# A change to a kernel

A Trainium2 kernel in Tile. Each change is traced through the code before it is run; then its result is given, and at the end why.

## The reference

~~~python
import jax
import jax.numpy as jnp
from jax import lax
import numpy as np
D_MODEL = 1024
BATCH = 1
SEQ = 2048
DEPTH = 1
CHUNK = 64
HEAD_DIM = 64
D_RWKV = 512
D_ATT = 512
D_MIX = D_RWKV + D_ATT
N_RWKV_HEADS = D_RWKV // HEAD_DIM
N_ATT_HEADS = D_ATT // HEAD_DIM
LORA_W = 64
LORA_A = 64
N_LEFT_CHUNKS = 8
BAND = (N_LEFT_CHUNKS + 1) * CHUNK
REL_CLIP = 128
N_REL = CHUNK + REL_CLIP
RMS_EPS = 1e-6
GN_EPS = 64e-5
D_SHIFT = 4 * D_RWKV + LORA_W + LORA_A
D_IN = D_SHIFT + 4 * D_ATT
kernel_name = 'hybrid_rwkv7_chunkattn_adaln_trunk'
def rms_norm(x, g):
    x32 = x.astype(jnp.float32)
    y = x32 * lax.rsqrt(jnp.mean(x32 * x32, axis=-1, keepdims=True) + RMS_EPS)
    return y.astype(x.dtype) * g
def token_shift(p, mu):
    prev = jnp.pad(p, ((0, 0), (1, 0), (0, 0)))[:, :-1]
    return p + mu * (prev - p)
def rwkv7_step(state, inp):
    r_t, w_t, k_t, v_t, a_t, b_t = inp
    sa = jnp.einsum('bhij,bhj->bhi', state, a_t)
    state = state * w_t[:, :, None, :] + sa[..., None] * b_t[:, :, None, :] + v_t[..., None] * k_t[:, :, None, :]
    y = jnp.einsum('bhij,bhj->bhi', state, r_t)
    return state, y
def rwkv7_mix(ps, w0, w2, a0, a2, k_k, k_a, r_k, lnx_g, lnx_b):
    b_, s_, _ = ps.shape
    f32 = jnp.float32
    r, k, v, g, wd, ad = jnp.split(ps, [D_RWKV, 2 * D_RWKV, 3 * D_RWKV, 4 * D_RWKV, 4 * D_RWKV + LORA_W], axis=-1)
    w_log = -jax.nn.softplus(-(w0 + jnp.tanh(wd) @ w2).astype(f32)) - 0.5
    decay = jnp.exp(-jnp.exp(w_log))
    a = jax.nn.sigmoid((a0 + ad @ a2).astype(f32))
    heads = lambda t: t.astype(f32).reshape(b_, s_, N_RWKV_HEADS, HEAD_DIM)
    r, k, v, decay, a = heads(r), heads(k), heads(v), heads(decay), heads(a)
    kk = k * k_k.astype(f32).reshape(N_RWKV_HEADS, HEAD_DIM)
    kk = kk / jnp.maximum(jnp.sqrt(jnp.sum(kk * kk, axis=-1, keepdims=True)), 1e-12)
    k = k * (1.0 + (a - 1.0) * k_a.astype(f32).reshape(N_RWKV_HEADS, HEAD_DIM))
    seq_first = lambda t: jnp.moveaxis(t, 1, 0)
    state0 = jnp.zeros((b_, N_RWKV_HEADS, HEAD_DIM, HEAD_DIM), f32)
    _, y = lax.scan(rwkv7_step, state0, (seq_first(r), seq_first(decay), seq_first(k), seq_first(v), seq_first(-kk), seq_first(kk * a)))
    y = jnp.moveaxis(y, 0, 1)
    mean = jnp.mean(y, axis=-1, keepdims=True)
    yc = y - mean
    y = yc * lax.rsqrt(jnp.mean(yc * yc, axis=-1, keepdims=True) + GN_EPS)
    y = y.reshape(b_, s_, D_RWKV) * lnx_g.astype(f32) + lnx_b.astype(f32)
    bonus = jnp.sum(r * k * r_k.astype(f32), axis=-1, keepdims=True) * v
    y = y + bonus.reshape(b_, s_, D_RWKV)
    return y.astype(ps.dtype), g
def chunk_band_attention(q, k, v, q_g, k_g, rel_bias):
    b_, s_, _ = q.shape
    nc = s_ // CHUNK
    pad = N_LEFT_CHUNKS * CHUNK
    def heads(t):
        return t.reshape(b_, s_, N_ATT_HEADS, HEAD_DIM).transpose(0, 2, 1, 3)
    q = heads(rms_norm(q.reshape(b_, s_, N_ATT_HEADS, HEAD_DIM), q_g).reshape(b_, s_, D_ATT))
    k = heads(rms_norm(k.reshape(b_, s_, N_ATT_HEADS, HEAD_DIM), k_g).reshape(b_, s_, D_ATT))
    v = heads(v)
    qc = q.reshape(b_, N_ATT_HEADS, nc, CHUNK, HEAD_DIM)
    def band(t):
        tp = jnp.pad(t, ((0, 0), (0, 0), (pad, 0), (0, 0))).reshape(b_, N_ATT_HEADS, nc + N_LEFT_CHUNKS, CHUNK, HEAD_DIM)
        return jnp.concatenate([tp[:, :, i:i + nc] for i in range(N_LEFT_CHUNKS + 1)], axis=3)
    kb, vb = band(k), band(v)
    s = jnp.einsum('bhnqd,bhnkd->bhnqk', qc, kb).astype(jnp.float32) * (HEAD_DIM ** -0.5)
    dist = jnp.arange(CHUNK)[:, None] + pad - jnp.arange(BAND)[None, :]
    rel_idx = jnp.clip(dist, -(CHUNK - 1), REL_CLIP) + (CHUNK - 1)
    bias = rel_bias[:, rel_idx].astype(jnp.float32)
    valid = (jnp.arange(nc)[:, None] * CHUNK + jnp.arange(BAND)[None, :] - pad) >= 0
    s = s + bias[None, :, None]
    s = jnp.where(valid[None, None, :, None, :], s, -1e30)
    p = jax.nn.softmax(s, axis=-1).astype(v.dtype)
    o = jnp.einsum('bhnqk,bhnkd->bhnqd', p, vb)
    return o.reshape(b_, N_ATT_HEADS, s_, HEAD_DIM).transpose(0, 2, 1, 3).reshape(b_, s_, D_ATT)
def setup_inputs(seed: int = 0) -> dict:
    key = jax.random.key(seed)
    ks = jax.random.split(key, 22)
    n = lambda i, shape: jax.random.normal(ks[i], shape, jnp.float32)
    L = DEPTH
    return {
        'x': n(0, (BATCH, SEQ, D_MODEL)),
        'c': n(1, (BATCH, D_MODEL)),
        'norm_g': 1.0 + 0.1 * n(2, (L, D_MODEL)),
        'w_ada': n(3, (L, D_MODEL, 3 * D_MODEL)) * (0.5 * D_MODEL ** -0.5),
        'b_ada': 0.02 * n(4, (L, 3 * D_MODEL)),
        'w_in': n(5, (L, D_MODEL, D_IN)) * (D_MODEL ** -0.5),
        'mu_shift': jax.random.uniform(ks[6], (L, D_SHIFT), jnp.float32),
        'w0': -1.0 + 0.5 * n(7, (L, D_RWKV)),
        'w2': n(8, (L, LORA_W, D_RWKV)) * (0.5 * LORA_W ** -0.5),
        'a0': 0.5 * n(9, (L, D_RWKV)),
        'a2': n(10, (L, LORA_A, D_RWKV)) * (0.5 * LORA_A ** -0.5),
        'k_k': 0.85 + 0.05 * n(11, (L, D_RWKV)),
        'k_a': 1.0 + 0.05 * n(12, (L, D_RWKV)),
        'r_k': 0.1 * n(13, (L, N_RWKV_HEADS, HEAD_DIM)),
        'lnx_g': 1.0 + 0.1 * n(14, (L, D_RWKV)),
        'lnx_b': 0.02 * n(15, (L, D_RWKV)),
        'q_norm_g': 1.0 + 0.1 * n(16, (L, HEAD_DIM)),
        'k_norm_g': 1.0 + 0.1 * n(17, (L, HEAD_DIM)),
        'rel_bias': 0.5 * n(18, (L, N_ATT_HEADS, N_REL)),
        'w_out': n(19, (L, D_MIX, D_MODEL)) * (D_MIX ** -0.5),
    }
def reference(x, c, norm_g, w_ada, b_ada, w_in, mu_shift, w0, w2, a0, a2, k_k, k_a, r_k, lnx_g, lnx_b, q_norm_g, k_norm_g, rel_bias, w_out):
    c_act = jax.nn.silu(c)
    for l in range(DEPTH):
        mod = c_act @ w_ada[l] + b_ada[l]
        shift, scale, gate = jnp.split(mod, 3, axis=-1)
        h = rms_norm(x, norm_g[l]) * (1.0 + scale[:, None, :]) + shift[:, None, :]
        proj = h @ w_in[l]
        ps = token_shift(proj[..., :D_SHIFT], mu_shift[l])
        pa = proj[..., D_SHIFT:]
        y_r, g_r = rwkv7_mix(ps, w0[l], w2[l], a0[l], a2[l], k_k[l], k_a[l], r_k[l], lnx_g[l], lnx_b[l])
        q, ka, va, g_a = jnp.split(pa, 4, axis=-1)
        y_a = chunk_band_attention(q, ka, va, q_norm_g[l], k_norm_g[l], rel_bias[l])
        y = jnp.concatenate([y_r * jax.nn.silu(g_r), y_a * jax.nn.silu(g_a)], axis=-1)
        x = x + gate[:, None, :] * (y @ w_out[l])
    return x
_drawn_inputs = setup_inputs
def setup_inputs(seed=0):
    import zlib
    import numpy as np
    out = dict(_drawn_inputs(seed))
    spreads = {}
    factors = {'b_ada': 4.614,
     'w2': 5.488,
     'k_k': 40.344,
     'k_a': 7.012,
     'lnx_g': 5.127,
     'lnx_b': 27.27,
     'q_norm_g': 8.0,
     'k_norm_g': 8.0,
     'rel_bias': 8.0}
    for name, (base, spread) in spreads.items():
        noise = np.random.default_rng([zlib.crc32(name.encode()), seed]).standard_normal(out[name].shape)
        drawn = base * np.exp(spread * noise) if base else spread * noise
        out[name] = jnp.asarray(drawn.astype(out[name].dtype))
    for name, factor in factors.items():
        out[name] = (out[name] * factor).astype(out[name].dtype)
    return out
~~~

## The kernel

This version passes the check below. Parts that the changes do not touch are left out, as marked.

~~~python
import math
from contextlib import ExitStack, nullcontext
import numpy as np
import concourse.bass as bass
import concourse.tile as tile
from concourse import mybir
F32 = mybir.dt.float32
F32R = mybir.dt.float32r
BF16 = mybir.dt.bfloat16
AF = mybir.ActivationFunctionType
ALU = mybir.AluOpType
AX = mybir.AxisListType
PSUM = bass.MemoryType.PSUM
DRAM = bass.MemoryType.DRAM
# ... lines 15 to 20 stand in the diff
NP = 4
TA = 512
TR = 256
NCB = TR // 64
C0 = math.exp(-0.5)
BIG = 1e30
SC = {}
_o = 0
for _n, _w in [("ng", 8), ("bada", 24), ("mu", 17), ("w0", 4), ("a0", 4), ("kk", 4), ("ka", 4),
               ("rk", 4), ("lg", 4), ("lb", 4), ("qg", 1), ("kg", 1), ("rbc", 8), ("c", 8)]:
    SC[_n] = (_o, _o + _w)
    _o += _w
NSC = _o
PN = 3
I0, I1 = 0.02, 0.3
HB = 2
# ... lines 37 to 47 stand in the diff
NCP = CS["ma"][0]
def consts():
    c = np.zeros((P, NCS), np.float32)
    a = lambda n: c[:, CS[n][0]:CS[n][1]]
    a("ident")[:] = np.eye(P)
    s = np.arange(P)[:, None] % 64
    t = np.arange(P)[None, :]
    a("mq")[:] = np.where(t < 64, s <= t, s < t - 64)
# ... lines 56 to 61 stand in the diff
    return c
def body(tc, nc, x, xT, wi, wadaT, wadaG, wo, sc, cst, bx, w2, a2, cb, eyes, outT):
    ctx = ExitStack()
    with ctx:
        pool = lambda name, st=ctx, **k: st.enter_context(tc.tile_pool(name=name, **k))
        cp = pool("cp", bufs=1)
        dp = pool("dp", bufs=1, space=DRAM)
        wx = pool("wx", bufs=2)
        psp = pool("psp", bufs=2, space=PSUM)
        y_d = dp.tile([NP, P, S], F32, name="y_d")
        ar_d = dp.tile([NP, P, 2 * S], F32, name="ar_d")
        kb_d = dp.tile([NP, P, 2 * S], F32, name="kb_d")
        bv_d = dp.tile([NP, P, S], F32, name="bv_d")
        v_d = dp.tile([NP, P, S], F32, name="v_d")
        sg_d = dp.tile([NP, P, S], F32, name="sg_d")
        sct = cp.tile([P, NSC], F32, name="sct")
        nc.sync.dma_start(out=sct, in_=sc)
        cs = cp.tile([P, NCP], F32, name="cs")
        nc.sync.dma_start(out=cs, in_=cst[:, 0:NCP])
        col = lambda n, i: sct[:, SC[n][0] + i:SC[n][0] + i + 1]
        cols = lambda n: sct[:, SC[n][0]:SC[n][1]]
        C = lambda n: cs[:, CS[n][0]:CS[n][1]]
        ident = C("ident")
# ... lines 85 to 90 left out
        nhalf = cp.tile([P, 16], F32, name="nhalf")
        nc.gpsimd.memset(nhalf, -0.5)
        one = cp.tile([P, 1], F32, name="one")
        nc.gpsimd.memset(one, 1.0)
        def sub(eng, out, full, hi):
            eng.tensor_tensor(out=out, in0=full, in1=hi.bitcast(F32), op=ALU.subtract)
        ld1 = [None]
        def split_half(src, q):
            return split(src[:, q * 512:(q + 1) * 512])
        def split(src):
            raw = wx.tile([P, 512], F32, name="raw", tag="raw", bufs=3)
            ld1[0] = nc.sync.dma_start(out=(raw if len(src.shape) == 2 else raw.rearrange("p (a b) -> p a b", b=src.shape[2])), in_=src)
            hi = wx.tile([P, 512], F32R, name="whi", tag="whi", bufs=3)
            nc.scalar.copy(out=hi, in_=raw)
            lo = wx.tile([P, 512], F32R, name="wlo", tag="wlo", bufs=3)
            sub(nc.gpsimd, lo, raw, hi)
            return hi, lo
        def gemm_k(ps, w, h, k, kw, first, last):
            (wh, wl), (hh, hl) = w, h
            f = slice(kw * P, kw * P + P)
            nc.tensor.matmul(ps, lhsT=wh[:, f], rhs=hh[:, k, :], start=first, stop=False)
            nc.tensor.matmul(ps, lhsT=wh[:, f], rhs=hl[:, k, :], start=False, stop=False)
            nc.tensor.matmul(ps, lhsT=wl[:, f], rhs=hh[:, k, :], start=False, stop=last)
        def gemm(ps, src, h):
            ws = [split_half(src, q) for q in range(2)]
            for k in range(KT):
                gemm_k(ps, ws[k // 4], h, k, k % 4, k == 0, k == KT - 1)
        modv = cp.tile([P, 24], F32, name="modv")
        wcall = cp.tile([P, NP, S // 64], F32, name="wcall")
        def mod_part(wp, sil, ms):
            for m in ms:
                w = wp.tile([P, D], F32, name="wada", bufs=7)
                nc.sync.dma_start(out=w, in_=wadaT[m])
                nc.vector.tensor_tensor_reduce(out=w, in0=w, in1=sil, scale=1.0, scalar=0.0, op0=ALU.mult, op1=ALU.add,
# ... lines 125 to 132 stand in the diff
    xa_d = dp.tile([KT, P, S], F32, name="xa_d")
    yr_d = dp.tile([NP, P, S], F32, name="yr_d")
    rq = pool("rq", e["ctx"], bufs=1, side="right", reuse_waits="tile")
    NB = S // TR
    l_d = dp.tile([NB, NCB * 2 * 8, 32, 32], F32, name="l_d")
    xt_d = dp.tile([NB, NCB * 2 * 8, 32, 32], F32, name="xt_d")
    blk_st = {}
    late = [None]
    def home(b, first):
        return late[0] if b % 3 == 2 else first
    def load2(name, src, b):
        o = home(b, ra).tile([P, NP, NCB, 2, 64], F32, name=f"{name}{b % 3}", bufs=1)
        nc.sync.dma_start(out=o.rearrange("p k a b c -> p k (a b c)"),
                          in_=src[:, :, 2 * b * TR:2 * (b + 1) * TR].rearrange("k p t -> p k t"))
        return o
    def diag(b, q, blk):
        o = 64 - 64 * q + 32 * blk
        g = blk_st[b]["g"].rearrange("p c (k q) t -> p q (c k) t", q=2)
        return g[o:o + 32, q, :, 64 + 32 * blk:96 + 32 * blk]
    def dview(d, b, q, blk):
        return d[b].rearrange("(k q h) s t -> k q s h t", k=2, q=2)[blk, q]
    def prefetch(b):
        blk_st[b] = dict(ar=load2("ar", ar_d, b), kb=load2("kb", kb_d, b))
    def qchunk(b, c, psa):
        s_ = blk_st[b]
        ar, kb = s_["ar"], s_["kb"]
        if c == 0:
            s_["g"] = home(b, rq).tile([P, NCB, 8, P], F32, name=f"g{b % 3}", bufs=1)
        g = s_["g"]
        pqs = [psa("ps_q").rearrange("p (a b) -> p a b", b=P) for _ in range(2)]
        with tc.manual_schedule(engines=PE_ONLY):
            for i in range(4):
                for q in range(2):
                    hr = slice(64 * q, 64 * q + 64)
                    nc.tensor.matmul(pqs[q][:, i, :], lhsT=kb[hr, i, c, :, :].rearrange("p a b -> p (a b)"),
                                     rhs=ar[hr, i, c, :, :], start=(i == 0), stop=(i == 3))
        for q in range(2):
            nc.vector.tensor_tensor(out=g[:, c, q::2, :], in0=pqs[q], in1=C("mq").unsqueeze(1).broadcast_to([P, 4, P]), op=ALU.mult)
        if c == NCB - 1:
            for blk in range(2):
                for q in range(2):
                    nc.sync.dma_start(out=dview(l_d, b, q, blk), in_=diag(b, q, blk))
    def qmat(b, psa):
        prefetch(b)
        for c in range(NCB):
            qchunk(b, c, psa)
            yield
    def inv(b):
        lt = rq.tile([P, 32, 32], F32, name="lt", bufs=1)
        xt = rq.tile([P, 16, 32], F32, name="xtt", bufs=1)
        nc.sync.dma_start(out=xt.rearrange("p a b -> p (a b)"), in_=eyes)
# ... lines 184 to 189 stand in the diff
            nc.vector.tensor_tensor(out=pv_, in0=xt[:, 0:nj, s].unsqueeze(2).broadcast_to([P, nj, nt]),
                                    in1=lt[:, s, s + 1:32].unsqueeze(1).broadcast_to([P, nj, nt]), op=ALU.mult)
            nc.vector.tensor_tensor(out=xt[:, 0:nj, s + 1:32], in0=xt[:, 0:nj, s + 1:32], in1=pv_, op=ALU.add)
            yield
        for q in range(2):
            nc.sync.dma_start(out=xt_d[b, :, q::2, :], in_=xt[64 * q:64 * q + 64])
# ... lines 196 to 225 stand in the diff
def run(*items):
    N = 60
    done = [0] * len(items)
    for i in range(1, N + 1):
        for j, (g, n, f0, f1) in enumerate(items):
            want = int(n * min(1.0, max(0.0, (i / N - f0) / (f1 - f0))) + 1e-6)
            while done[j] < want:
                next(g, None)
                done[j] += 1
def drain(g):
    for _ in g:
        pass
def phase_a(tc, nc, e):
    x, xT, wi, bx, cst, cb, wadaG, w2, a2 = (e[k] for k in ("x", "xT", "wi", "bx", "cst", "cb", "wadaG", "w2", "a2"))
    C, col, cols, ident, derived = (e[k] for k in ("C", "col", "cols", "ident", "derived"))
    g1, modv, wcall, nhalf, psp, wx, pool, one = (e[k] for k in ("g1", "modv", "wcall", "nhalf", "psp", "wx", "pool", "one"))
    y_d, ar_d, kb_d, bv_d, v_d, sg_d = (e[k] for k in ("y_d", "ar_d", "kb_d", "bv_d", "v_d", "sg_d"))
    gemm, gemm_k, split, mod_part, sub, ld1 = (e[k] for k in ("gemm", "gemm_k", "split", "mod_part", "sub", "ld1"))
    st = ExitStack()
    with st:
        ap = pool("ap", st, bufs=1)
        ps_t = pool("ps_t", st, bufs=3, space=PSUM)
# ... lines 248 to 256 left out
        def TT(o, i0, i1, eng=nc.vector):
            eng.tensor_tensor(out=o, in0=i0, in1=i1, op=ALU.mult)
        def TS(eng, o, i, a, b):
            eng.tensor_scalar(out=o, in0=i, scalar1=a, scalar2=b, op0=ALU.mult, op1=ALU.add)
        c8 = lambda t: t.rearrange("p (c t) -> p c t", t=64)
        def bcast_t(name, rb):
            pr = pst(name)
            for i in range(4):
                nc.tensor.transpose(pr[:, i * P:(i + 1) * P], rb[:, i * P:(i + 1) * P], ident)
            return pr
        def load_x(b):
            ss = ap.tile([P, 8], F32, name="ss", bufs=2)
            for i in range(8):
                xt = ap.tile([P, 512], F32, name="xt", tag="xt", bufs=2)
# ... lines 271 to 275 left out
        def load_x0():
# ... lines 277 to 286 left out
            ps = pst("ps_ss")
# ... lines 288 to 338 left out
        first = [psp.tile([P, 512], F32, name=f"ps_first{i}", tag="pj") for i in range(2)] + [pst("ps_first2"), pst("ps_first3")]
# ... lines 340 to 371 left out
        for src in (w2, a2):
# ... lines 373 to 376 left out
            hi, lo = (ap.tile([P, 512], F32R, name=f"lw{len(lws)}{i}") for i in range(2))
# ... lines 378 to 383 left out
        bones = ap.tile([P, P], F32R, name="bonesr")
# ... lines 385 to 391 left out
        ma, mb = mab[:, 0:384], mab[:, 384:640]
# ... lines 393 to 397 left out
                nc.tensor.matmul(sm[o, j:j + 2], lhsT=sq[:, i * 64:(i + 1) * 64], rhs=C("bo2"), start=True, stop=True)
# ... lines 399 to 401 left out
        def proj(b, p, h, hold):
# ... lines 403 to 409 left out
            def gm(j):
                if b + p == 0:
                    return first[j]
                ps = psp.tile([P, 512], F32, name="ps_qkvg", tag="pj")
                gemm(ps, wi[17 + 4 * j + p], h)
                return ps
            for j in range(2):
                ps = gm(j)
# ... lines 418 to 426 left out
            ps = gm(2)
# ... lines 428 to 430 left out
            rq = ap.tile([P, 16], F32, name="rq", bufs=2)
# ... lines 432 to 438 left out
            ps = gm(3)
# ... lines 440 to 475 left out
        def attn(b, p, hold):
# ... lines 477 to 488 left out
            for u in range(2):
# ... lines 490 to 493 left out
                for hh_ in range(2):
                    for v in range(2):
# ... lines 496 to 516 left out
                        for lo in range(0, nk, 3):
                            hi = min(nk, lo + 3)
# ... lines 519 to 538 left out
                for h2 in range(2):
                    hr = slice(64 * h2, 64 * h2 + 64)
# ... lines 541 to 547 left out
        def shift(b, ft, h, out):
            ps = psp.tile([P, 512], F32, name="ps_r", tag="pj")
# ... lines 550 to 558 left out
        def rproj(b, p, h):
            tsl = slice(b * TA, b * TA + TA)
            tsl2 = slice(2 * b * TA, 2 * b * TA + 2 * TA)
            if p == 0:
                lo = W("lora")
# ... lines 564 to 566 left out
                for q in range(2):
                    hr = slice(64 * q, 64 * q + 64)
                    hi = lor[0][q][0:64]
# ... lines 570 to 597 left out
            nc.vector.tensor_tensor_scan(sig, C("scan"), sig, 0.0, ALU.mult, ALU.add)
# ... lines 599 to 622 left out
            for q in range(2):
                hr = slice(64 * q, 64 * q + 64)
# ... lines 625 to 635 left out
            pb = psm("ps_b")
            for i in range(2):
                nc.tensor.matmul(pb, lhsT=bones, rhs=rks[i], start=(i == 0), stop=(i == 1))
            bv = r1
# ... lines 640 to 645 left out
        def gate():
# ... lines 647 to 650 left out
            for hf in range(2):
                acc = W("gacc")
                for k in range(KT):
                    w = wx.tile([P, 512], F32, name="raw", tag="raw", bufs=3)
# ... lines 655 to 659 left out
                    if k % 2 == 1:
                        yield
                ps = pst("ps_gate")
                for m in range(4):
                    nc.tensor.matmul(ps[:, m:m + 1], lhsT=acc[:, m * P:(m + 1) * P], rhs=one, start=True, stop=True)
                o = 16 + 4 * hf
                nc.vector.tensor_tensor(out=modv[:, o:o + 4], in0=ps[:, 0:4], in1=cols("bada")[:, o:o + 4], op=ALU.add)
                yield
        nblk = S // TA
        std = [(f"p{p} r{p}", "-1" if p == 0 else str(p - 1)) for p in range(NP)]
        prev = None
        for b in range(nblk):
            h = h0 if b == 0 else build_h(b, rb_next)
            holds = [[] for _ in range(NP)]
            jobs = {f"p{p}": (proj(b, p, h, holds[p]), 4) for p in range(NP)}
            jobs.update({f"r{p}": (rproj(b, p, h), 9) for p in range(NP)})
            att = {str(p): attn(b, p, holds[p]) for p in range(NP)}
            att["-1"] = prev
            for u, (gj, aj) in enumerate(std if b + 1 < nblk else LAST):
                if b + 1 == nblk and aj == "3":
                    kst.close()
                    ra = pool("ra", e["ctx"], bufs=1, side="right", reuse_waits="tile")
                if u == 1 and b + 1 < nblk:
                    with (tc.issue_after(ld1[0].ins) if b == 0 else nullcontext()):
                        rb_next = load_x(b + 1)
                gj = [jobs[n] for n in gj.split()]
                aj = [att[n] for n in aj.split() if att[n] is not None]
                g, a = seq(*(t[0] for t in gj)), seq(*aj)
                gt = gate() if (b, u) == GU else iter(())
                run((g, sum(t[1] for t in gj) + EX, 0, 1), (a, 8 * len(aj), F0, F1), (gt, 10, G0, G1))
                drain(gt)
                drain(a)
                drain(g)
            prev = att[str(NP - 1)]
            if b + 1 < nblk:
                for _ in range(NPRE):
                    next(prev)
        late = [jobs[n] for n in LATE.split()]
        ast.close()
# ... lines 699 to 713 stand in the diff
    st = ExitStack()
    with st:
        rp = pool("rp", st, bufs=1, reuse_waits="tile")
        q_["late"][0] = rp
        ps_m = pool("ps_mr", st, bufs=2, space=PSUM, reuse_waits="tile")
# ... lines 719 to 729 stand in the diff
            b, c = divmod(n, NCB)
            s_ = blk_st[b]
            return s_["ar"][:, :, c], s_["kb"][:, :, c], s_["g"][:, c]
        def state_keys(n):
            kb = of(n)[1]
            pk = psm("ps_kt")
            for p in range(NP):
                nc.tensor.transpose(pk[:, p * P:(p + 1) * P], kb[:, p].rearrange("p a b -> p (a b)"), ident)
# ... lines 738 to 765 stand in the diff
                a = 64 - 64 * q
                nc.scalar.copy(out=t1s[n][a + 32:a + 64], in_=pms[q][a + 32:a + 64])
        def merge2(n):
            g = of(n)[2]
            pms = [psm(f"ps_mh{q}")[:, 0:128].rearrange("p (a b) -> p a b", b=32) for q in range(2)]
            for i in range(4):
                for q in range(2):
                    a = 64 - 64 * q
                    nc.tensor.matmul(pms[q][a:a + 32, i, :], lhsT=t1s[n][a + 32:a + 64, i, :], rhs=g[a + 32:a + 64, 2 * i + q, 96:128],
                                     start=(i == 0), stop=(i == 3))
            for q in range(2):
                a = 64 - 64 * q
                nc.scalar.copy(out=g[a:a + 32, q::2, 96:128], in_=pms[q][a:a + 32])
        def from_values(n):
            g = of(n)[2]
            pys[n] = [ps_y.tile([P, NP, 64], F32, name=f"ps_py{q}", tag=f"y{q}") for q in range(2)]
            for i in range(NP):
                for q, (hr, ho) in enumerate(HALVES):
# ... lines 784 to 795 stand in the diff
            pus = [ps_u.tile([P, NP, 64], F32, name=f"ps_u{q}", tag="u") for q in range(2)]
# ... lines 797 to 813 stand in the diff
            yr = slice(64 * (n % 2), 64 * (n % 2) + 64)
            for i in range(NP):
                for q, (hr, _) in enumerate(HALVES):
                    nc.tensor.matmul(pys[n][q][hr, i, :], lhsT=ar[hr, i, 0, :], rhs=z[hr, i, :], start=(i == 0), stop=False)
            for i in range(NP):
                for q, (hr, _) in enumerate(HALVES):
                    nc.tensor.matmul(pys[n][q][hr, i, :], lhsT=g[:, 2 * i + q, 0:64], rhs=uvs[n][:, 2 * i + q, :],
# ... lines 821 to 943 stand in the diff
    fm = lambda v: v.reshape(-1, P).T
    x = f["x"][0]
    wt = lambda w: w.reshape(KT, P, -1, P).transpose(2, 1, 0, 3).reshape(-1, P, D)
    rb = f["rel_bias"][0]
    dup = lambda v: np.concatenate([v, v])[:, None]
    parts = {
        "ng": fm(f["norm_g"][0]), "bada": fm(f["b_ada"][0]), "mu": fm(f["mu_shift"][0]), "w0": fm(f["w0"][0]),
        "a0": fm(f["a0"][0]), "kk": fm(f["k_k"][0]), "ka": fm(f["k_a"][0]), "rk": fm(f["r_k"][0].reshape(-1)),
        "lg": fm(f["lnx_g"][0]), "lb": fm(f["lnx_b"][0]), "qg": dup(f["q_norm_g"][0]), "kg": dup(f["k_norm_g"][0]),
        "c": fm(f["c"][0]), "rbc": np.broadcast_to(rb[:, 191], (P, 8)),
    }
    dist = 128 + np.arange(P)[:, None] - np.arange(256)[None, :]
    idx = np.clip(dist, -63, 128) + 63
    return {
        "x": x.reshape(16, P, D), "xT": x.T.reshape(KT, P, S), "wi": wt(f["w_in"][0]), "wadaT": f["w_ada"][0].T.reshape(24, P, D)[:16], "wadaG": f["w_ada"][0][:, 2 * D:].reshape(KT, P, D),
        "wo": wt(f["w_out"][0]), "sc": np.concatenate([parts[n] for n in SC], axis=1), "cst": consts(),
        "cb": np.broadcast_to(f["c"][0], (P, D)), "bx": rb[:, idx].transpose(1, 0, 2), "w2": f["w2"][0], "a2": f["a2"][0],
        "eyes": np.repeat(np.eye(32, dtype=np.float32).reshape(16, 2, 32).transpose(1, 0, 2).reshape(2, 512), 64, axis=0),
    }
def kernel(**inputs):
    import concourse.bacc as bacc
    from concourse.bass_utils import run_bass_kernel_spmd as run
    nc = bacc.Bacc("TRN2", target_bir_lowering=False, num_devices=1)
    arrays, args = {}, {}
    for n, v in layout(inputs).items():
        v = np.ascontiguousarray(v)
        arrays["in_" + n] = v
        args[n] = nc.dram_tensor("in_" + n, v.shape, mybir.dt.from_np(v.dtype), kind="ExternalInput").ap()
    args["outT"] = nc.dram_tensor("out_0", _OUT, F32, kind="ExternalOutput").ap()
    with tile.TileContext(nc, **TCARGS) as tc:
        body(tc, nc, **args)
    r = run(nc, [arrays], core_ids=[0])
    o = np.asarray(r.results[0]["out_0"])
    return np.ascontiguousarray(o.reshape(D, S).T).reshape(1, S, D)
~~~

## The check

Each version is built for the chip and then run in the instruction-level simulator with its race detector on. The run must end, and the outputs must be finite and agree with the reference within bounds. A version can fail by a data race, a semaphore race, a deadlock, NaN or inf, wrong values, a read of memory that it has not written, or a refusal by the build. The simulator fills memory that was never written with NaN and refuses most reads of bytes that still belong to an earlier tile. Tile gives a tile its slot at its first write; tiles of one tag take their slots in the order in which the code first writes them, while other ready work may be reordered; a deadlock over slots is found when the kernel is built. The race detector takes semaphore waits and drains, with what follows from them, as order. Queue order serves between TensorE's matmuls and transposes, except in the row-tile case below; on another engine it does not order a compute instruction's write after an earlier compute instruction's read, whatever the distance. It also counts as data races, when nothing orders them, two engines on one PSUM bank and 32-partition quadrant, reads included; two matmuls from different row tiles of one tiling mode into one bank and quadrant; and two Pool instructions in which different Q7 cores both read or both write the same 16 partitions, the cores being counted from each operand's start partition. A wait on an engine's compute instruction covers its earlier compute instructions. Most reads of SBUF or PSUM bytes last written under another tensor's name are refused, padding included.

## Change 1, to the kernel above

~~~diff
--- before.py
+++ after.py
@@ -15,6 +15,7 @@
 P = 128
 TCARGS = dict(schedule_with_timeline_sim=True)
 PE_ONLY = {mybir.EngineType.PE}
+PINNED = {mybir.EngineType.PE, mybir.EngineType.DVE, mybir.EngineType.Activation}
 S = 2048
 D = 1024
 KT = D // P
@@ -37,11 +38,10 @@
 EX = 0
 LAST, LATE = [("p0 r0", "-1"), ("p1 r1", "0"), ("p2", "1"), ("p3 r2", "2"), ("", "3")], "r3"
 G0, G1, GU, A0 = 0, 1, (1, 3), 0
-N0, FS = 26, [24] * 7 + [60]
 F0, F1, NPRE = 0.01, 0.97, 1
 CS = {}
 _o = 0
-for _n, _w in [("ident", 128), ("mq", 128), ("bo2", 2), ("scan", TA), ("ma", 384), ("mb", 256), ("bones", 128)]:
+for _n, _w in [("ident", 128), ("mq", 128), ("bo2", 2), ("scan", TA), ("ma", 384), ("mb", 256), ("bones", 128), ("cen", 128)]:
     CS[_n] = (_o, _o + _w)
     _o += _w
 NCS = _o
@@ -56,6 +56,7 @@
     blk = (np.arange(P)[:, None] // 64 == np.arange(P)[None, :] // 64)
     a("bones")[:] = blk
     a("bo2")[:] = blk[:, ::64]
+    a("cen")[:] = np.eye(P) - blk / 64.0
     a("ma")[64:, 0:64] = BIG
     a("mb")[:64, 192:] = BIG
     a("scan")[:] = (np.arange(TA) % 64 != 0)
@@ -125,8 +126,8 @@
                                                accum_out=modv[:, m:m + 1])
                 nc.vector.tensor_tensor(out=modv[:, m:m + 1], in0=modv[:, m:m + 1], in1=col("bada", m), op=ALU.add)
         g1 = derived(8)
-        q, att0 = phase_a(tc, nc, locals())
-        phase_r(tc, nc, locals(), q, att0)
+        q = phase_a(tc, nc, locals())
+        phase_r(tc, nc, locals(), q)
 def q_setup(tc, nc, e, ra):
     eyes, pool, dp, C, ar_d, kb_d, y_d = (e[k] for k in ("eyes", "pool", "dp", "C", "ar_d", "kb_d", "y_d"))
     wo, xT, outT, psp, modv, split_half, gemm_k, sub = (e[k] for k in ("wo", "xT", "outT", "psp", "modv", "split_half", "gemm_k", "sub"))
@@ -184,6 +185,7 @@
         for q in range(2):
             nc.sync.dma_start(out=lt[64 * q:64 * q + 64], in_=l_d[b])
         pd = rq.tile([P, 512], F32, name="pd", bufs=1)
+        yield
         for s in range(31):
             nj, nt = s // 2 + 1, 31 - s
             pv_ = pd[:, 0:nj * nt].rearrange("p (a b) -> p a b", b=nt)
@@ -196,30 +198,29 @@
         for blk in range(2):
             for q in range(2):
                 nc.sync.dma_start(out=diag(b, q, blk), in_=dview(xt_d, b, q, blk))
-    def output(b, half, t0=0, n=512):
-        tsl = slice(b * 512 + t0, b * 512 + t0 + n)
-        src, dst, y = (xT, xa_d, y_d) if half else (xa_d, outT, yr_d)
+    def output(b, half):
+        tsl = slice(b * 512, b * 512 + 512)
         yh, yl = [], []
         for k in range(4):
-            r = rq.tile([P, 512], F32, name="yraw", bufs=2)[:, 0:n]
-            nc.sync.dma_start(out=r, in_=y[k, :, tsl])
-            yh.append(ra.tile([P, 512], F32R, name=f"yh{k}", bufs=1)[:, 0:n])
+            r = rq.tile([P, 512], F32, name="yraw", bufs=4)
+            nc.sync.dma_start(out=r, in_=y_d[k, :, tsl])
+            yh.append(ra.tile([P, 512], F32R, name=f"yh{k}", bufs=1))
             nc.scalar.copy(out=yh[k], in_=r)
-            yl.append(ra.tile([P, 512], F32R, name=f"yl{k}", bufs=1)[:, 0:n])
+            yl.append(ra.tile([P, 512], F32R, name=f"yl{k}", bufs=1))
             sub(nc.gpsimd, yl[k], r, yh[k])
         for m in range(KT):
             w = split_half(wo[m], half)
-            xt = rq.tile([P, 512], F32, name="xres", bufs=3)[:, 0:n]
-            nc.sync.dma_start(out=xt, in_=src[m, :, tsl])
-            ps = psp.tile([P, 512], F32, name="ps_out", tag="pj")[:, 0:n]
+            xt = rq.tile([P, 512], F32, name="xres", bufs=3)
+            nc.sync.dma_start(out=xt, in_=xT[m, :, tsl])
+            ps = psp.tile([P, 512], F32, name="ps_out", tag="pj")
             for k in range(4):
                 gemm_k(ps, w, (yh[k].unsqueeze(1), yl[k].unsqueeze(1)), 0, k, k == 0, k == 3)
                 if k < 3:
                     yield
             nc.vector.scalar_tensor_tensor(out=xt, in0=ps, scalar=modv[:, 16 + m:17 + m], in1=xt, op0=ALU.mult, op1=ALU.add)
-            nc.gpsimd.dma_start(out=dst[m, :, tsl], in_=xt)
-            yield
-    return dict(xa_d=xa_d, yr_d=yr_d, ra=ra, prefetch=prefetch, st=blk_st, qchunk=qchunk, qmat=qmat, inv=inv, output=output, late=late)
+            nc.gpsimd.dma_start(out=xa_d[m, :, tsl], in_=xt)
+            yield
+    return dict(xa_d=xa_d, yr_d=yr_d, y_d=y_d, rq=rq, ra=ra, prefetch=prefetch, st=blk_st, qchunk=qchunk, qmat=qmat, inv=inv, output=output, late=late)
 def seq(*gs):
     for g in gs:
         yield from g
@@ -699,15 +700,16 @@
         q = q_setup(tc, nc, e, ra)
         att0 = q["output"](0, 1)
         gs = seq(*(t[0] for t in late)), seq(q["qmat"](0, pst), q["inv"](0), q["qmat"](1, pst))
-        run((gs[0], 9 * len(late), 0, 1), (gs[1], 40, 0, 1), (att0, N0, A0, 1))
+        run((gs[0], 9 * len(late), 0, 1), (gs[1], 41, 0, 1), (att0, 32, A0, 1))
         for g in gs:
             drain(g)
-        return q, att0
-def phase_r(tc, nc, e, q_, att0):
+        drain(att0)
+        return q
+def phase_r(tc, nc, e, q_):
     C, col, ident = (e[k] for k in ("C", "col", "ident"))
-    nhalf, pool, wcall = (e[k] for k in ("nhalf", "pool", "wcall"))
-    bv_d, v_d, sg_d, wo, outT, wx, psp, modv = (e[k] for k in ("bv_d", "v_d", "sg_d", "wo", "outT", "wx", "psp", "modv"))
-    xa_d, yr_d, ra, blk_st, output = (q_[k] for k in ("xa_d", "yr_d", "ra", "st", "output"))
+    nhalf, pool, wcall, sub, gemm_k = (e[k] for k in ("nhalf", "pool", "wcall", "sub", "gemm_k"))
+    bv_d, v_d, sg_d, wo, xT, cst, outT, wx, psp, modv = (e[k] for k in ("bv_d", "v_d", "sg_d", "wo", "xT", "cst", "outT", "wx", "psp", "modv"))
+    xa_d, yr_d, y_d, rq, ra, blk_st = (q_[k] for k in ("xa_d", "yr_d", "y_d", "rq", "ra", "st"))
     NB, NCH = S // TR, S // 64
     LO, HI = slice(0, 64), slice(64, 128)
     HALVES = ((LO, HI), (HI, LO))
@@ -719,11 +721,10 @@
         ps_y = pool("ps_y", st, bufs=1, space=PSUM, reuse_waits="tile")
         ps_u = pool("ps_u", st, bufs=2, space=PSUM, reuse_waits="tile")
         psm = lambda name: ps_m.tile([P, 512], F32, name=name, tag="m")
-        pinned = lambda: tc.manual_schedule(engines=PE_ONLY)
         bc = lambda t: t.unsqueeze(2).broadcast_to([P, 8, 64])
-        kts, uvs, x1s, t1s, pys, pairs, last = {}, {}, {}, {}, {}, {}, []
+        kts, uvs, x1s, t1s, pys, vfs, sides, fins = {}, {}, {}, {}, {}, {}, {}, []
         def load_pair(name, src, m):
-            o = rp.tile([P, NP, P], F32, name=name, bufs=2)
+            o = rp.tile([P, NP, P], F32, name=name, bufs=1)
             nc.sync.dma_start(out=o, in_=src[:, :, m * P:(m + 1) * P].rearrange("k p t -> p k t"))
             return o
         def of(n):
@@ -738,28 +739,29 @@
             kts[n] = rp.tile([P, 8, 64], F32, name="kt", bufs=2)
             nc.scalar.copy(out=kts[n].rearrange("p a b -> p (a b)"), in_=pk)
         def values(n):
-            vf = pairs[n // 2][0]
+            vf = vfs.pop(n // 2)
             pv = psm("ps_vr")
             for p in range(NP):
-                nc.tensor.transpose(pv[:, p * P:(p + 1) * P], vf[:, p], ident)
+                nc.tensor.matmul(pv[:, p * P:(p + 1) * P], lhsT=vf[:, p], rhs=cen, start=(p == 0), stop=(p == NP - 1))
             pv = pv.rearrange("p (a b) -> p a b", b=64)
             for d in range(2):
-                uvs[n + d] = rp.tile([P, 8, 64], F32, name="uv", bufs=4)
+                uvs[n + d] = rp.tile([P, 8, 64], F32, name="uv", bufs=3)
                 for q, (hr, _) in enumerate(HALVES):
                     nc.scalar.copy(out=uvs[n + d][hr, q::2, :], in_=pv[64 * d:64 * d + 64, q::2, :])
-        def turn(n):
-            g = of(n)[2]
-            x1s[n] = rp.tile([P, 4, 32], F32, name="x1", bufs=1)
+        def turn(b):
+            g = blk_st[b]["g"]
+            x1s[b] = rp.tile([P, NCB, 4, 32], F32, name="x1", bufs=1)
             for q in range(2):
                 a = 64 - 64 * q
-                nc.vector.transpose(out=x1s[n][a:a + 32], in_=g[a:a + 32, q::2, 64:96])
+                nc.vector.transpose(out=x1s[b][a:a + 32], in_=g[a:a + 32, :, q::2, 64:96])
         def merge1(n):
             g = of(n)[2]
+            x1 = x1s[n // NCB][:, n % NCB]
             pms = [psm(f"ps_mg{q}")[:, 0:128].rearrange("p (a b) -> p a b", b=32) for q in range(2)]
             for i in range(4):
                 for q in range(2):
                     a = 64 - 64 * q
-                    nc.tensor.matmul(pms[q][a + 32:a + 64, i, :], lhsT=g[a:a + 32, 2 * i + q, 96:128], rhs=x1s[n][a:a + 32, i, :],
+                    nc.tensor.matmul(pms[q][a + 32:a + 64, i, :], lhsT=g[a:a + 32, 2 * i + q, 96:128], rhs=x1[a:a + 32, i, :],
                                      start=(i == 0), stop=(i == 3))
             t1s[n] = rp.tile([P, 4, 32], F32, name="mg", bufs=1)
             for q in range(2):
@@ -784,12 +786,12 @@
                     nc.tensor.matmul(pys[n][q][ho, i, :], lhsT=g[hr, 2 * i + q, 64:128], rhs=uvs[n][hr, 2 * i + q, :], start=(i == 0), stop=False)
         def from_state(n, z):
             ar = of(n)[0]
-            pb = rp.tile([P, 4, 64], F32, name="pb", bufs=2)
+            pb = rp.tile([P, 4, 64], F32, name="pb", bufs=1)
             for i in range(NP):
                 for q, (hr, ho) in enumerate(HALVES):
                     nc.tensor.matmul(pys[n][q][ho, i, :], lhsT=ar[hr, i, 1, :], rhs=z[hr, i, :], start=False, stop=(i == 3))
-            nc.scalar.copy(out=pb[HI], in_=pys[n][0][HI])
-            nc.vector.tensor_copy(out=pb[LO], in_=pys[n][1][LO])
+            for q, (hr, ho) in enumerate(HALVES):
+                nc.scalar.copy(out=pb[ho], in_=pys[n][q][ho])
             return pb
         def solve(n, pb):
             g = of(n)[2]
@@ -797,17 +799,16 @@
             for i in range(NP):
                 for q, (hr, ho) in enumerate(HALVES):
                     nc.tensor.matmul(pus[q][ho, i, :], lhsT=g[ho, 2 * i + q, 64:128], rhs=pb[ho, i, :], start=(i == 0), stop=(i == 3))
-            nc.scalar.copy(out=uvs[n][HI, 0::2, :], in_=pus[0][HI])
-            nc.vector.tensor_copy(out=uvs[n][LO, 1::2, :], in_=pus[1][LO])
+            for q, (hr, ho) in enumerate(HALVES):
+                nc.scalar.copy(out=uvs[n][ho, q::2, :], in_=pus[q][ho])
         def state(n, z):
             pz = ps_u.tile([P, NP, 64], F32, name="ps_z", tag="u")
             for i in range(NP):
                 for q, (hr, _) in enumerate(HALVES):
                     nc.tensor.matmul(pz[hr, i, :], lhsT=kts[n][:, 2 * i + q, :], rhs=uvs[n][:, 2 * i + q, :], start=(i == 0), stop=(i == 3))
-            za = rp.tile([P, NP, 64], F32, name="za", bufs=1)
-            nc.vector.tensor_tensor(out=za, in0=pz, in1=z, op=ALU.add)
             zn = rp.tile([P, NP, 64], F32, name="z", tag="z", bufs=2)
-            nc.vector.tensor_tensor(out=zn, in0=za, in1=wcall[:, :, n].unsqueeze(2).broadcast_to([P, NP, 64]), op=ALU.mult)
+            nc.vector.tensor_tensor(out=zn, in0=pz, in1=z, op=ALU.add)
+            nc.vector.tensor_tensor(out=zn, in0=zn, in1=wcall[:, :, n].unsqueeze(2).broadcast_to([P, NP, 64]), op=ALU.mult)
             return zn
         def read_out(n, z, ys):
             ar, _, g = of(n)
@@ -821,123 +822,184 @@
                                      start=False, stop=(i == 3))
             for q, (hr, _) in enumerate(HALVES):
                 nc.scalar.copy(out=ys[yr, q::2, :], in_=pys[n][q][hr])
-        def gn1(ys):
-            s1 = rp.tile([P, 8], F32, name="s1", bufs=2)
-            nc.vector.tensor_reduce(out=s1, in_=ys, axis=AX.X, op=ALU.add)
-            nc.vector.tensor_scalar(out=s1, in0=s1, scalar1=-1.0 / 64, scalar2=None, op0=ALU.mult)
-            nc.gpsimd.tensor_tensor(out=ys, in0=ys, in1=bc(s1), op=ALU.add)
+        def square(ys):
             ysq = rp.tile([P, 8, 64], F32, name="ysq", bufs=1)
             nc.scalar.activation(ysq, ys, AF.Square)
+            return ysq
+        def spread(ysq):
             s2 = rp.tile([P, 8], F32, name="s2", bufs=2)
             nc.vector.tensor_reduce(out=s2, in_=ysq, axis=AX.X, op=ALU.add)
             nc.vector.tensor_scalar(out=s2, in0=s2, scalar1=1.0 / 64, scalar2=64e-5, op0=ALU.mult, op1=ALU.add)
             rs = rp.tile([P, 8], F32, name="rsg", bufs=2)
             nc.gpsimd.tensor_tensor(out=rs, in0=s2, in1=nhalf[:, 0:8], op=ALU.pow)
             return rs
-        def gn2(m, ys, rs):
-            _, gg, bv = pairs.pop(m)
+        def scaled(ys, rs):
             nc.vector.tensor_tensor(out=ys, in0=ys, in1=bc(rs), op=ALU.mult)
+        def flip(ys):
             pf = psm("ps_yf")
             for p in range(NP):
                 nc.tensor.transpose(pf[:, p * P:(p + 1) * P], ys[:, 2 * p:2 * p + 2, :].rearrange("p a b -> p (a b)"), ident)
             yf = rp.tile([P, NP, P], F32, name="yf", bufs=2)
             for p in range(NP):
                 nc.scalar.activation(yf[:, p, :], pf[:, p * P:(p + 1) * P], AF.Identity, scale=col("lg", p), bias=col("lb", p))
+            return yf
+        def gated(m, yf):
+            gg, bv = sides.pop(m)
             nc.vector.tensor_tensor(out=yf, in0=yf, in1=bv, op=ALU.add)
             nc.vector.scalar_tensor_tensor(out=yf, in0=yf, scalar=0.5, in1=gg, op0=ALU.mult, op1=ALU.mult)
-            if m >= NCH // 2 - 2:
-                last.append(yf)
+            j = m - (NCH // 2 - 2)
+            if j < 0:
+                nc.sync.dma_start(out=yr_d[:, :, m * P:(m + 1) * P].rearrange("k p t -> p k t"), in_=yf)
+                return
+            if j == 0:
+                fins.extend(rp.tile([P, NP, 2, P], F32R, name=f"fin{i}", tag=t, bufs=1) for i, t in enumerate(("ar2", "kb2")))
+            nc.scalar.copy(out=fins[0][:, :, j, :], in_=yf)
+            sub(nc.vector, fins[1][:, :, j, :], yf, fins[0][:, :, j, :])
+        def load_sides(m):
+            sides[m] = load_pair("gg", sg_d, m), load_pair("bv", bv_d, m)
+        wres = {}
+        def load_w(m, half):
+            raw = wx.tile([P, 512], F32, name="raw", tag="raw", bufs=3)
+            nc.sync.dma_start(out=raw, in_=wo[m, :, half * 512:half * 512 + 512])
+            if m < 3:
+                hi, lo = (wx.tile([P, 512], F32R, name=t, tag=t, bufs=3) for t in ("whi", "wlo"))
             else:
-                nc.sync.dma_start(out=yr_d[:, :, m * P:(m + 1) * P].rearrange("k p t -> p k t"), in_=yf)
-        def out_last(j):
-            tsl = slice(S - 256 + j * P, S - 128 + j * P)
-            xt = rp.tile([P, KT, P], F32, name="xlast", bufs=1)
-            nc.sync.dma_start(out=xt, in_=xa_d[:, :, tsl].rearrange("m p t -> p m t"))
-            for hf in range(2):
-                ps = psp.tile([P, 4, P], F32, name="ps_last", tag="pj")
-                for i in range(4):
-                    m = 4 * hf + i
-                    w = wx.tile([P, 512], F32, name="raw", tag="raw", bufs=3)
-                    nc.sync.dma_start(out=w, in_=wo[m, :, 0:512])
+                hi, lo = (rp.tile([P, 512], F32R, name=f"{t}{m}", bufs=1) for t in ("wrh", "wrl"))
+            nc.scalar.copy(out=hi, in_=raw)
+            sub(nc.vector, lo, raw, hi)
+            wres[m] = hi, lo
+        def fetch_y(job, k):
+            b, half, t0, n = job
+            r = rq.tile([P, 512], F32, name="yraw", bufs=4)[:, 0:n]
+            nc.sync.dma_start(out=r, in_=(y_d if half else yr_d)[k, :, b * 512 + t0:b * 512 + t0 + n])
+            return r
+        def split_y(r, k):
+            n = r.shape[1]
+            hi, lo = (ra.tile([P, 512], F32R, name=f"{t}{k}", bufs=1)[:, 0:n] for t in ("yh", "yl"))
+            nc.scalar.copy(out=hi, in_=r)
+            sub(nc.gpsimd, lo, r, hi)
+            return hi.unsqueeze(1), lo.unsqueeze(1)
+        def outputs(jobs, fin):
+            ys = None
+            late = None
+            for ji, job in enumerate(jobs):
+                b, half, t0, n = job
+                tsl = slice(b * 512 + t0, b * 512 + t0 + n)
+                src, dst = (xT, xa_d) if half else (xa_d, outT)
+                nxt = jobs[ji + 1] if ji + 1 < len(jobs) else None
+                if fin:
+                    ys = [tuple(f[:, k].rearrange("p a b -> p (a b)").unsqueeze(1) for f in fins) for k in range(4)]
+                elif ys is None:
+                    ys = [split_y(fetch_y(job, k), k) for k in range(4)]
+                ny, raws = [], []
+                for m in range(KT):
+                    xt = rq.tile([P, 512], F32, name="xres", bufs=3)[:, 0:n]
+                    nc.sync.dma_start(out=xt, in_=src[m, :, tsl])
+                    ps = psp.tile([P, 512], F32, name="ps_out", tag="pj")[:, 0:n]
+                    if m == 4 and nxt:
+                        raws = [fetch_y(nxt, k) for k in range(4)]
                     for k in range(4):
-                        nc.tensor.matmul(ps[:, i, :], lhsT=w[:, k * P:(k + 1) * P], rhs=last[j][:, k, :], start=(i + k == 0), stop=(i + k == 6))
-                    yield
-                for i in range(4):
-                    m = 4 * hf + i
-                    nc.vector.scalar_tensor_tensor(out=xt[:, m, :], in0=ps[:, i, :], scalar=modv[:, 16 + m:17 + m], in1=xt[:, m, :],
-                                                   op0=ALU.mult, op1=ALU.add)
-                nc.gpsimd.dma_start(out=outT[4 * hf:4 * hf + 4, :, tsl].rearrange("m p t -> p m t"), in_=xt[:, 4 * hf:4 * hf + 4, :])
-        fill = seq(att0, *(output(b, half) for b, half in ((1, 1), (2, 1), (0, 0), (3, 1), (1, 0), (2, 0))), output(3, 0, 0, 256))
+                        gemm_k(ps, wres[m], ys[k], 0, k, k == 0, k == 3)
+                        if m == KT - 1 and nxt:
+                            ny.append(split_y(raws[k], k))
+                        if k == 3 and half and nxt and nxt[1] == 0:
+                            load_w(m, 0)
+                        if k == 0 and late:
+                            late()
+                            late = None
+                        if k == 3:
+                            def late(xt=xt, ps=ps, m=m, dst=dst, tsl=tsl):
+                                nc.vector.scalar_tensor_tensor(out=xt, in0=ps, scalar=modv[:, 16 + m:17 + m], in1=xt, op0=ALU.mult, op1=ALU.add)
+                                nc.gpsimd.dma_start(out=dst[m, :, tsl], in_=xt)
+                        yield
+                ys = ny
+                if not nxt:
+                    late()
+                    late = None
+        jobs = [(b, 1, 0, 512) for b in (1, 2, 3)] + [(b, 0, 0, 512) for b in (0, 1, 2)] + [(3, 0, 0, 256)]
+        fill = outputs(jobs, False)
         work = dict(inv=iter(()), calls=0, done=0)
-        def gap(n=1):
-            for _ in range(n):
-                next(fill, None)
+        def gap():
+            next(fill, None)
             work["calls"] += 1
-            want = min(32, max(0, 32 * (work["calls"] - 4) // 14))
+            want = min(32, max(0, 2 * (work["calls"] - 4)))
             while work["done"] < want:
                 next(work["inv"], None)
                 work["done"] += 1
-        def begin(n):
-            state_keys(n)
-            turn(n)
-        with pinned():
+        cen = rp.tile([P, P], F32, name="cen", bufs=1)
+        nc.sync.dma_start(out=cen, in_=cst[:, CS["cen"][0]:CS["cen"][1]])
+        with tc.manual_schedule(engines=PINNED):
+            for m in range(KT):
+                load_w(m, 1)
             z = rp.tile([P, NP, 64], F32, name="z", tag="z", bufs=2)
             nc.gpsimd.memset(z, 0.0)
-            pairs[0] = [load_pair("vf", v_d, 0)]
+            vfs[0] = load_pair("vf", v_d, 0)
+            load_sides(0)
+            turn(0)
+            state_keys(0)
             values(0)
-            begin(0)
             merge1(0)
             gap()
             merge2(0)
             gap()
             from_values(0)
-            pend = ys = None
+            pend = None
             for n in range(NCH):
                 b, c = divmod(n, NCB)
+                even, more = n % 2 == 0, n + 1 < NCH
                 if c == 0:
                     if b + 2 < NB:
                         q_["prefetch"](b + 2)
                     work.update(inv=q_["inv"](b + 1) if b + 1 < NB else iter(()), calls=0, done=0)
-                more = n + 1 < NCH
+                    next(work["inv"], None)
                 pb = from_state(n, z)
                 gap()
                 if more:
-                    begin(n + 1)
+                    state_keys(n + 1)
+                solve(n, pb)
+                if even and more:
+                    vfs[n // 2 + 1] = load_pair("vf", v_d, n // 2 + 1) if n + 2 < NCH else None
+                if even and pend is not None:
+                    scaled(*pend[1:])
                 gap()
-                solve(n, pb)
+                gap()
+                yf = None
+                if even and pend is not None:
+                    yf = flip(pend[1])
+                elif not even and more:
+                    values(n + 1)
+                zn = state(n, z)
+                if even:
+                    ys = rp.tile([P, 8, 64], F32, name="ys", bufs=1)
+                read_out(n, z, ys)
+                z = zn
+                if not even:
+                    ysq = square(ys)
+                gap()
+                if yf is not None:
+                    gated(pend[0], yf)
+                    load_sides(n // 2)
                 gap()
                 if more:
+                    if c == NCB - 1:
+                        turn(b + 1)
                     merge1(n + 1)
-                if n % 2 == 0:
-                    pairs[n // 2] += [load_pair("gg", sg_d, n // 2), load_pair("bv", bv_d, n // 2)]
-                elif more:
-                    pairs[(n + 1) // 2] = [load_pair("vf", v_d, (n + 1) // 2)]
-                gap()
-                if n % 2 == 0 and pend is not None:
-                    gn2(*pend)
-                elif n % 2 == 1 and more:
-                    values(n + 1)
-                zn = state(n, z)
-                if n % 2 == 0:
-                    ys = rp.tile([P, 8, 64], F32, name="ys", bufs=2)
-                read_out(n, z, ys)
-                z = zn
                 gap()
                 if more:
                     merge2(n + 1)
-                if n % 2 == 1:
-                    pend = (n // 2, ys, gn1(ys))
-                gap()
+                if not even:
+                    pend = n // 2, ys, spread(ysq)
                 if b + 2 < NB:
                     q_["qchunk"](b + 2, c, psm)
                 if more:
                     from_values(n + 1)
-            for _ in range(20):
+            for _ in range(12):
                 next(fill, None)
-            gn2(*pend)
+            scaled(*pend[1:])
+            yf = flip(pend[1])
             drain(fill)
-            drain(out_last(0))
-            drain(out_last(1))
+            gated(pend[0], yf)
+            drain(outputs([(3, 0, 256, 256)], True))
 _OUT = (KT, P, S)
 def layout(a):
     f = {k: np.ascontiguousarray(np.asarray(v)) for k, v in a.items()}
~~~

### Trace

**Step 1. The hunks in order.**
- Constants: `PINNED` adds DVE and Activation to the manual schedule; `N0, FS` are dropped; a 128-wide `cen` follows `bones` in `cst`.
- `body`: `phase_a` returns only `q`.
- `inv`: one extra `yield` before the `s` loop.
- `output`: always 512 wide and half 1; `yraw` goes from 2 to 4 bufs.
- `phase_a`: 41 steps for the `q` work, and `att0` is drained there.
- `phase_r` tiles: `vf`, `gg`, `bv`, `pb` and `ys` go to 1 buf, `uv` to 3, `x1` becomes a whole block.
- `values`: matmul by `cen` into tag `m`; `gn1`'s mean subtraction goes.
- New `load_w`, `fetch_y`, `split_y` and `outputs`; tags `raw`, `whi`, `wlo`, `wrh*`, `wrl*`, `yh*`, `yl*`, `pj`; `fins` on tags `ar2`, `kb2`.
- Main loop: reordered, with new gap positions.

**Step 2. `cen`.** `cen.nc.sync.dma_start` reads `cst[:, CS["cen"][0]:CS["cen"][1]]`; `consts` fills it with `np.eye(P) - blk / 64.0`. `lhsT=vf[:, p], rhs=cen` gives the transposed values, less each head's mean over 64 channels. The state update acts on the value index only from outside (`v kᵀ` and right-multiplications), so a centred `v` gives a centred `y`, and the mean subtraction is not needed. `bv_d` is loaded separately. In PSUM `start=(p == 0)` clears the bank's bits, and the other three groups of columns find clear bits and overwrite, which is one of the two shared-bank idioms the Trainium skill gives under PSUM. The arithmetic holds.

**Step 3. Does `uv` with 3 bufs suffice under pinned order?** `values(0)` takes slots 0 and 1. `values(2)` at n=1 takes slot 2 and slot 0; the tile for n=0 was last read by `read_out(0)` in the previous trip. `values(4)` at n=3 takes the slots of 1 and 2, both finished, while 3 is live. Every awaited read precedes in code. Closed.

**Step 4. Other single buffers.** `vf` for pair 1 is loaded at n=0, after `values(0)`. `sides`: `load_sides(0)` comes before the loop; at n=2 `gated(0)` pops, then `load_sides(1)`; at n=30 `gated(14)` then `load_sides(15)`; the tail pops 15. `ys` is rewritten at even n by `read_out`, after `flip(pend[1])` in the same trip. `pb` is rewritten at `from_state(n+1)`, after `solve(n)`. No slot wait points forwards.

**Step 5. Is `inv(b+1)` done before `turn(b+1)`?** It needs 1 + 32 calls of `next`: the new yield, 31 loop yields, and the end that stores the inverses into `g`. The first is called at c=0. `want` = 2·(calls−4) reaches 32 at calls=20. A trip has six gaps: after `from_state`, two after `solve`, after `read_out`, after `gated`, after `merge1`. `turn(b+1)` at c=3 stands after 18+5 = 23 gaps. Done in time. `x1` of block b is last read by `merge1` at c=2, before `turn(b+1)`. The 41 in phase A equals 4+32+4 yields plus one.

**Step 6. `fins`.** They are allocated at `gated(14)`, n=30, on `ar2` and `kb2`. Block 5 is the last user of those tags, its reads end at n=23. Both `j` halves are written before `outputs(..., True)` reads them. 4 KiB fits in the 8 KiB slot. Fine.

**Step 7. `outputs`: slots.** `late` evacuates `ps_out` m after the k=0 step of m+1, so two `pj` slots serve. At m=7 `split_y(raws[k], k)` overwrites `yh{k}` after the last `gemm_k` that reads it. `load_w(m, 0)` comes after k=3 of the last half-1 job's m, so the old weight tile's last reader precedes it. These orders hold.

**Step 8. Is `yr_d` written before `fetch_y` reads it?** The writer is `gated(m, yf)`: `nc.sync.dma_start(out=yr_d[:, :, m * P:(m + 1) * P]...`. `pend` for pair m is set at the end of n=2m+1, and `gated(pend[0], yf)` runs at n=2m+2, between that trip's 4th and 5th... more exactly after its 4th gap. The reader is `if m == 4 and nxt: raws = [fetch_y(nxt, k) ...]`, with no test of progress.

Each job yields once per k, so 8·4 = 32 times. The jobs are (1,1), (2,1), (3,1), (0,0), (1,0), (2,0), (3,0 half), numbered 0 to 6. The fetch for the next job runs in step 32j + 17. Steps are taken by `gap()` only: 2 before the loop, then 6 per trip; trip n has gaps 6n+3 to 6n+8.

- For (0,0): j=2, step 81. Trip 13 covers 81 to 86. It needs pairs 0 to 3; `gated(3)` was at n=8. Written.
- For (1,0): j=3, step 113. Trip 18 covers 111 to 116. It needs pairs 4 to 7; `gated(7)` was at n=16. Written.
- For (2,0): j=4, step 145. Trip 23 covers 141 to 146, so this is the fifth gap of n=23. It needs pairs 8 to 11; `gated(11)` is at n=24. Not written.
- For the half of block 3: j=5, step 177, the first gap of n=29 (177 to 182). It needs pairs 12 and 13; `gated(13)` was at n=28. Written.

**Step 9. Recheck of the third case.** At n=23 `read_out(23)` has run, but `pend = 11, ys, ...` is set only after that trip's sixth gap, and `gated(11)` comes in the next trip. The slice read is `b * 512 + t0` = 1024 to 1536; pair 11 is columns 1408 to 1536. `yr_d` has no other writer in the printed lines: `output` reads `y_d` and writes `xa_d`. So 128 columns for each of four k are read before the only DMA that writes them is even traced. Tile derives a read-then-write order from this, not a write-then-read one; it holds the later write behind the fetch, so no race arises and no wait rescues the read. The bytes hold the simulator's NaN fill.

**Step 10. What follows.** Those columns are what `split_y` is to copy to `yh{k}` and `yl{k}` for job (2,0), for the matmuls that make `outT`. The origin is a read of never-written DRAM.

**Step 11. `xa_d`.** Job (0,0) reads `xa_d` block 0, written by the drained `att0`; blocks 1 to 3 are written by jobs 0 to 2, whose last `late` runs at step 97, long before the block-3 read. Closed.

**Step 12. Weighing.** Slots, `inv` timing, `cen` and `fins` close. The fetch for (2,0) precedes `gated(11)` in code on every schedule. The forecast is a read of memory that was never written, at `yr_d` columns 1408 to 1535; if it is only noticed by its value, it appears as NaN.

Verdict before the run: it reads memory that it has not written, or goes out of bounds (chance of passing: 6 in 100).

### Result

The version produced NaN or inf.

~~~text
NonfiniteError: yr_d_11926 has 16384 nan elements, 25%
~~~

## Trying a fix

Step 8 found it: the fetch for job (2, 0) at step 145 precedes `gated(11)`. Pair 11 is 128 of 512 columns, so 128·128 = 16384 NaN elements of `yr_d`, 25%. The fetch must follow gap 150; `m == 6` puts it at step 153.

~~~diff
--- before.py
+++ after.py
@@ -897,5 +897,5 @@
                     nc.sync.dma_start(out=xt, in_=src[m, :, tsl])
                     ps = psp.tile([P, 512], F32, name="ps_out", tag="pj")[:, 0:n]
-                    if m == 4 and nxt:
+                    if m == 6 and nxt:
                         raws = [fetch_y(nxt, k) for k in range(4)]
                     for k in range(4):
~~~

The fetches move to steps 89, 121, 153 and 185. Pair 11 is stored between gaps 150 and 151, and the other pairs earlier still, so every `yr_d` column is written first. `split_y` still follows at `m == 7`; the four `yraw` slots and all tile orders stay the same. The risk left is a race or wrong values in the last trips or the tail, which the NaN stop may have hidden. Chance of passing: 84 in 100.

The patched version passed the check.

The run confirms that the later fetch passes, in the simulator only; the patched version was not run on a chip. It cures the fault. It gives up lead: `split_y` begins four steps after the fetch, not twelve. Delaying only job (2, 0)'s fetch would also do, as the others were safe. The forecast's "the other pairs earlier still" is false: `gated(13)` stores pair 13 after gap 174, before the fetch at step 185.

## Why change 1 failed

The deciding rule comes from how Tile derives order: it follows the accesses as the code makes them, so a read traced before its only writer gets no dependency on it. Before the change, `output` loaded its `y` at the start of its own job. For (2, 0) that was step 167 after phase A, in n = 27, and `gn2` had stored pair 11 at n = 24. A chip would be harmed too: it would use whatever those DRAM bytes held and give a wrong block of `outT`. That was not run.

The trace in hindsight. Steps 8 and 9 decided it, and their counts hold when recounted. Step 8's "Steps are taken by `gap()` only" is true only up to the end of the loop: the 12 calls of `next(fill, None)` and `drain(fill)` after it take steps too, but all the `yr_d` fetches come before them. The trace ranked a read of unwritten memory first and named NaN as the other appearance; the result was NaN. The other `yr_d` fetches (steps 81, 113, 177) recount as safe. The patched version changes none of the slots, `inv`, `cen` or `fins`, so its pass bears out the trace on them, for the simulator only.

To carry over. When work paced by step counts is given a prefetch of a DRAM buffer that the same loop fills, compute the step of each fetch and of the last write it covers, for every job, since a read traced before its writer gets no dependency on it.
